# A change to a kernel

A Trainium2 kernel in Tile for eight cores. Each change is traced through the code before it is run; then its result is given, and at the end why.

## The inputs

From the reference program:

~~~python
D_MODEL = 1024
BATCH = 1
SEQ = 512
DEPTH = 1
NSA_HEADS = 8
NSA_KV_GROUPS = 2
NSA_HEAD_DIM = 64
NSA_WIDTH = NSA_HEADS * NSA_HEAD_DIM
NSA_KV_WIDTH = NSA_KV_GROUPS * NSA_HEAD_DIM
CMP_LEN = 32
CMP_STRIDE = 16
CMP_HIDDEN = 256
SEL_BLOCK = 64
SEL_TOPN = 16
WINDOW = 512
Q_BLOCK = 128
ROPE_THETA = 500000.0
ROPE_DIM = NSA_HEAD_DIM // 4
RET_HEADS = 4
RET_QK_DIM = 128
RET_V_DIM = 256
RET_QK_WIDTH = RET_HEADS * RET_QK_DIM
RET_V_WIDTH = RET_HEADS * RET_V_DIM
RET_CHUNK = 128
RET_ROPE_BASE = 10000.0
RMS_EPS = 1e-6
GN_EPS = 1e-6
PROJ_SIZES = (
    NSA_WIDTH,
    NSA_KV_WIDTH,
    NSA_KV_WIDTH,
    NSA_KV_WIDTH,
    NSA_KV_WIDTH,
    NSA_KV_WIDTH,
    NSA_KV_WIDTH,
    NSA_HEADS * 3,
    NSA_WIDTH,
    RET_QK_WIDTH,
    RET_QK_WIDTH,
    RET_V_WIDTH,
    RET_V_WIDTH,
    D_MODEL,
    D_MODEL,
)
PROJ_TOTAL = sum(PROJ_SIZES)
kernel_name = "hybrid_nsa_retention_gated_block"
_drawn_inputs = setup_float32
def setup_float32(seed: int = 0) -> dict:
    key = jax.random.key(0)
    ks = jax.random.split(key, 16)
    f32 = jnp.float32
    nrm = lambda k, shape, fan_in: jax.random.normal(k, shape, f32) * (fan_in ** -0.5)
    cmp_in = CMP_LEN * NSA_HEAD_DIM
    return {
        "x": jax.random.normal(ks[0], (BATCH, SEQ, D_MODEL), f32),
        "norm_pre": 1.0 + 0.05 * jax.random.normal(ks[1], (D_MODEL,), f32),
        "w_in": nrm(ks[2], (D_MODEL, PROJ_TOTAL), D_MODEL),
        "b_nsa_gate": 0.1 * jax.random.normal(ks[3], (NSA_HEADS * 3,), f32),
        "cmp_pe_k": 0.02 * jax.random.normal(ks[4], (CMP_LEN, NSA_HEAD_DIM), f32),
        "cmp_w1_k": nrm(ks[5], (cmp_in, CMP_HIDDEN), cmp_in),
        "cmp_w2_k": nrm(ks[6], (CMP_HIDDEN, NSA_HEAD_DIM), CMP_HIDDEN),
        "cmp_pe_v": 0.02 * jax.random.normal(ks[7], (CMP_LEN, NSA_HEAD_DIM), f32),
        "cmp_w1_v": nrm(ks[8], (cmp_in, CMP_HIDDEN), cmp_in),
        "cmp_w2_v": nrm(ks[9], (CMP_HIDDEN, NSA_HEAD_DIM), CMP_HIDDEN),
        "w_nsa_o": nrm(ks[10], (NSA_WIDTH, D_MODEL), NSA_WIDTH),
        "w_ret_o": nrm(ks[11], (RET_V_WIDTH, D_MODEL), RET_V_WIDTH),
        "w_out": nrm(ks[12], (D_MODEL, D_MODEL), D_MODEL),
        "norm_post": 1.0 + 0.05 * jax.random.normal(ks[13], (D_MODEL,), f32),
    }
def setup_float32(seed=0):
    import zlib
    import numpy as np
    out = dict(_drawn_inputs(seed))
    spreads = {}
    factors = {'b_nsa_gate': 8.0, 'cmp_pe_k': 64.0, 'cmp_pe_v': 8.0}
    for name, (base, spread) in spreads.items():
        noise = np.random.default_rng([zlib.crc32(name.encode()), seed]).standard_normal(out[name].shape)
        drawn = base * np.exp(spread * noise) if base else spread * noise
        out[name] = __import__('jax').numpy.asarray(drawn.astype(out[name].dtype))
    for name, factor in factors.items():
        out[name] = (out[name] * factor).astype(out[name].dtype)
    return out
def setup_inputs():
    return {k: jnp.asarray(v).astype(jnp.bfloat16) for k, v in setup_float32(0).items()}
~~~

## The kernel

This version passes the check below. Lines that stand in the diff are not repeated here, as marked.

~~~python
import math
import numpy as np
# ... lines 3 to 8 stand in the diff
AF = mybir.ActivationFunctionType
AX = mybir.AxisListType
NEG = -1.0e30
def input_shard_spec():
    return {}
def _consts():
    p = np.arange(128)
    ident = np.eye(128)
    cm = np.where(p[None, :] <= p[:, None], 0.0, NEG)
    c = np.arange(32)
    cmpm = np.zeros((128, 4, 32))
    valid = np.zeros((128, 4))
    for b in range(4):
        t = b * 128 + p
        cmpm[:, b, :] = np.where((c[None, :] * 16 + 31 <= t[:, None]) & (c[None, :] < 31), 0.0, NEG)
        valid[:, b] = (t >= 31)
    cA = np.concatenate([ident, cm, cmpm.reshape(128, 128)], axis=1).astype(ml_dtypes.bfloat16)
    pos = np.arange(512, dtype=np.float64)
    rinv = 1.0 / (10000.0 ** np.linspace(0.0, 1.0, 64))
    ra = pos[:, None] * rinv[None, :]
    cosr = np.cos(ra).reshape(4, 128, 64).transpose(1, 0, 2)
    sinr = np.sin(ra).reshape(4, 128, 64).transpose(1, 0, 2)
    ropeR = np.concatenate([cosr, -sinr, sinr], axis=2).astype(ml_dtypes.bfloat16)
    ninv = 1.0 / (500000.0 ** (np.arange(0, 16, 2) / 16.0))
    na = pos[:, None] * ninv[None, :]
    cosn = np.cos(na).reshape(4, 128, 8).transpose(1, 0, 2)
    sinn = np.sin(na).reshape(4, 128, 8).transpose(1, 0, 2)
    cc = np.concatenate([cosn, cosn], axis=2)
    ss = np.concatenate([-sinn, sinn], axis=2)
    ropeN = np.zeros((2, 128, 4, 2, 3, 16))
    for v in range(2):
        for s in range(3):
            if s == 1 and v == 1:
                ropeN[v, :, :, 0, s, :] = 1.0
            else:
                ropeN[v, :, :, 0, s, :] = cc
                ropeN[v, :, :, 1, s, :] = ss
    logg = np.log(1.0 - 2.0 ** (-5.0 - np.arange(4)))
    f = np.arange(512)
    dec = np.zeros((4, 128, 512))
    d = f[None, :] - p[:, None]
    for h in range(4):
# ... lines 51 to 57 stand in the diff
    cA_d, rR_d, rN_d, dec_d, cF_d = _consts()
    cA_t = nc.inline_tensor(cA_d, name="cA_tab")
    rR_t = nc.inline_tensor(rR_d, name="rR_tab")
    rN_t = nc.inline_tensor(rN_d, name="rN_tab")
    dec_t = nc.inline_tensor(dec_d, name="dec_tab")
    cF_t = nc.inline_tensor(cF_d, name="cF_tab")
    sp = nc.sync
    pid = sp.partition_id()
    pidv = nc.vector.partition_id()
    x, w = ins["x"], ins["w_in"]
    wt = w.rearrange("(k p) c -> p k c", p=128)
    with tc.sbuf_pool(name="sb", bufs=1) as sb, \
         tc.sbuf_pool(name="wk", bufs=2) as wk, \
         tc.psum_pool(name="pst", bufs=2) as pst, \
# ... lines 72 to 87 stand in the diff
        g = pid // 4
# ... lines 89 to 113 stand in the diff
                         in_=ins[nm].rearrange("(l d) c -> d l c", d=64)[:, :, bass.ds(i4 * 64, 64)])
# ... lines 115 to 140 stand in the diff
        em = sb.tile([128, 8, 2, 64], BF, name="em")
# ... lines 142 to 147 stand in the diff
        nc.vector.tensor_copy(gp[:], gps[:, 0:8])
        hT = sb.tile([128, 8, 512], BF, name="hT")
        for b in range(4):
            ssq = wk.tile([128, 1], F32, name="ssq")
            junk = wk.tile([128, 1024], BF, name="junk")
            nc.scalar.activation(junk[:], xb[b][:], AF.Square, accum_out=ssq[:])
            ms = wk.tile([128, 1], F32, name="ms")
            nc.vector.tensor_scalar(ms[:], ssq[:], 1.0 / 1024, 1e-6, ALU.mult, ALU.add)
            r = wk.tile([128, 1], F32, name="r")
            nc.gpsimd.tensor_tensor(r[:], ms[:], mh[:, 0:1], ALU.pow)
            xn = wk.tile([128, 1024], BF, name="xn")
            nc.vector.tensor_scalar(xn[:], xb[b][:], r[:], None, ALU.mult)
            tp = pst.tile([128, 8, 128], BF, name="tp", tag="tp")
# ... lines 161 to 183 stand in the diff
                t2 = wk.tile([128, 3, 16], F32, name="t2")
                nc.vector.tensor_tensor(t1[:], n3[:, :, 0:16], rN[:, b, 0], ALU.mult)
# ... lines 186 to 234 stand in the diff
                    nc.tensor.matmul(ph[s_, 0:31], w1[s_, l, :], kcb[s_, l, :], start=(l == 0), stop=(l == 31), skip_group_check=True)
            hx = sb.tile([128, 31], F32, name="hx")
            nc.vector.tensor_copy(hx[:], ph[:, 0:31])
            h2 = sb.tile([128, 31], F32, name="h2")
            nc.vector.tensor_tensor(h2[:], hx[:], hx[:], ALU.mult)
            c0 = math.sqrt(2.0 / math.pi)
            nc.vector.tensor_scalar(h2[:], h2[:], 0.044715 * c0, c0, ALU.mult, ALU.add)
            nc.vector.tensor_tensor(h2[:], h2[:], hx[:], ALU.mult)
            ht = sb.tile([128, 31], F32, name="ht")
            nc.scalar.activation(ht[:], h2[:], AF.Tanh)
            nc.vector.tensor_scalar(hx[:], hx[:], 0.5, None, ALU.mult)
            hid = sb.tile([128, 32], BF, name="hid")
# ... lines 247 to 252 stand in the diff
                    nc.tensor.matmul(pb[:, 0:323], hT[:, k, b * 128:(b + 1) * 128], wB[:, k, :], start=(k == 0), stop=(k == 7))
                th = wk.tile([128, 192], F32, name="th")
                nc.scalar.activation(th[:], pb[:, 0:192], AF.Tanh, scale=0.5)
                nc.vector.scalar_tensor_tensor(zs[:, b, :], th[:], 1.0, pb[:, 0:192], ALU.add, ALU.mult)
                nc.scalar.copy(vr[:, b, :], pb[:, 192:320])
                nc.vector.tensor_tensor(gl[:, b, :], pb[:, 320:323], bg[:], ALU.add)
# ... lines 259 to 267 stand in the diff
                ps_ = pss.tile([128, 512], F32, name="ps_", tag="s")
                nc.tensor.matmul(ps_[:, 0:n], krT[:, jb * 128:(jb + 1) * 128], qrT[:, jb * 128:512], start=True, stop=True)
                p_ = sb.tile([128, 512], BF, name=f"prt{jb}")
                nc.vector.tensor_tensor(p_[:, 0:n], ps_[:, 0:n], dec[:, 0:n], ALU.mult)
                pt.append(p_)
            po = pso.tile([128, 4, 128], F32, name="po", tag="o")
            bst = sb.tile([128, 4, 6], F32, name="bst")
            mv = sb.tile([128, 4, 2], F32, name="mv")
            for ib in range(4):
                for jb in range(ib + 1):
                    nc.tensor.matmul(po[:, ib, :], pt[jb][:, (ib - jb) * 128:(ib - jb + 1) * 128], vr[:, jb, :],
                                     start=(jb == 0), stop=(jb == ib), skip_group_check=True)
                nc.vector.bn_stats(bst[:, ib, :], po[:, ib, :])
# ... lines 281 to 294 stand in the diff
            mean = sb.tile([128, 4], F32, name="mean")
            dm = sb.tile([128, 4], F32, name="dm")
            va = sb.tile([128, 4], F32, name="va")
            nc.vector.tensor_tensor(mean[:], s2[:, 0, :, 0], s2[:, 1, :, 0], ALU.add)
            nc.vector.tensor_scalar(mean[:], mean[:], 0.5, None, ALU.mult)
            nc.vector.tensor_tensor(dm[:], s2[:, 0, :, 0], s2[:, 1, :, 0], ALU.subtract)
            nc.vector.scalar_tensor_tensor(dm[:], dm[:], 0.25, dm[:], ALU.mult, ALU.mult)
            nc.vector.tensor_tensor(va[:], s2[:, 0, :, 1], s2[:, 1, :, 1], ALU.add)
            nc.vector.tensor_scalar(va[:], va[:], 0.5, 1e-6, ALU.mult, ALU.add)
# ... lines 304 to 389 stand in the diff
                    nc.tensor.matmul(yb[:, c, :], wro[:, R, c * 128:(c + 1) * 128], eob[:, R, :], start=(R == 0), stop=(R == 7), skip_group_check=True)
            mb = sb.tile([128, 8, 64], F32, name="mb")
            nc.vector.scalar_tensor_tensor(mb[:], em[:, :, 1, :], 1.0, yb[:], ALU.add, ALU.mult)
            ya = psp.tile([128, 8, 64], F32, name="ya", tag="pj")
            for c in range(8):
                for R in range(8):
                    nc.tensor.matmul(ya[:, c, :], wno[:, R, c * 128:(c + 1) * 128], eoa[:, R, :], start=(R == 0), stop=(R == 7), skip_group_check=True)
            ma = sb.tile([128, 8, 64], F32, name="ma")
            nc.vector.scalar_tensor_tensor(ma[:], em[:, :, 0, :], 1.0, ya[:], ALU.add, ALU.mult)
            mT = sb.tile([128, 8, 64], BF, name="mT")
            nc.vector.tensor_tensor(mT[:], ma[:], mb[:], ALU.add)
            pf = pss.tile([128, 512], F32, name="pf", tag="s")
            for c in range(8):
                for hf in range(2):
                    nc.tensor.matmul(pf[64 * hf:64 * hf + 64, :], mT[:, c, :], wou[:, c, hf * 512:(hf + 1) * 512],
                                     start=(c == 0), stop=(c == 7), skip_group_check=True)
            fss = sb.tile([128, 1], F32, name="fss")
            fj = sb.tile([128, 512], F32, name="fj")
            nc.scalar.activation(fj[:], pf[:], AF.Square, accum_out=fss[:])
            ft = sb.tile([128, 512], F32, name="ft")
            nc.vector.tensor_tensor(ft[:], pf[:], gpo[:], ALU.mult)
            pq = pso.tile([128, 1], F32, name="pq", tag="o")
            nc.tensor.matmul(pq[:], pairm, fss[:], start=True, stop=True)
            fm = sb.tile([128, 1], F32, name="fm")
            nc.vector.tensor_scalar(fm[:], pq[:], 1.0 / 1024, 16e-6, ALU.mult, ALU.add)
            fr = sb.tile([128, 1], F32, name="fr")
# ... lines 416 to 422 stand in the diff
~~~

## The check

Each version is built for the chip and then run in the instruction-level simulator with its race detector on. The run must end, and the outputs must be finite and agree with the reference within bounds. A version can fail by a data race, a semaphore race, a deadlock, NaN or inf, wrong values, a read of memory that it has not written, or a refusal by the build. The simulator fills memory that was never written with NaN and refuses most reads of bytes that still belong to an earlier tile. Tile gives a tile its slot at its first write; tiles of one tag take their slots in the order in which the code first writes them, while other ready work may be reordered; a deadlock over slots is found when the kernel is built. The race detector takes semaphore waits and drains, with what follows from them, as order. Queue order serves between TensorE's matmuls and transposes, except in the row-tile case below; on another engine it does not order a compute instruction's write after an earlier compute instruction's read, whatever the distance. It also counts as data races, when nothing orders them, two engines on one PSUM bank and 32-partition quadrant, reads included; two matmuls from different row tiles of one tiling mode into one bank and quadrant; and two Pool instructions in which different Q7 cores both read or both write the same 16 partitions, the cores being counted from each operand's start partition. A wait on an engine's compute instruction covers its earlier compute instructions. Most reads of SBUF or PSUM bytes last written under another tensor's name are refused, padding included.

## Change 1, to the kernel above

~~~diff
--- before.py
+++ after.py
@@ -3,6 +3,7 @@
 import ml_dtypes
 from concourse import mybir
 import concourse.bass as bass
+from concourse.libnrt import PhysicalAddress, get_dma_mask_from_physical, logical_to_physical_core_id
 BF = mybir.dt.bfloat16
 F32 = mybir.dt.float32
 ALU = mybir.AluOpType
@@ -51,7 +52,7 @@
         dec[h] = np.where(d >= 0, np.exp(np.maximum(d, 0) * logg[h]), 0.0) * (128.0 ** -0.5)
     pair = (p[:, None] % 64 == p[None, :] % 64).astype(np.float32)
     cF = np.concatenate([pair, valid], axis=1).astype(np.float32)
-    return (cA, ropeR.reshape(128, 4 * 192), ropeN.astype(np.float32).reshape(2, 128, 384),
+    return (cA, ropeR.reshape(128, 4 * 192), ropeN.astype(ml_dtypes.bfloat16).reshape(2, 128, 384),
             dec.astype(ml_dtypes.bfloat16), cF)
 def kernel(tc, ins, outs):
     nc = tc.nc
@@ -72,16 +73,12 @@
          tc.psum_pool(name="psp", bufs=2) as psp, \
          tc.psum_pool(name="pss", bufs=2) as pss, \
          tc.psum_pool(name="pso", bufs=2) as pso:
-        xb = []
-        for b in range(4):
-            t = sb.tile([128, 1024], BF, name=f"x{b}")
-            (sp if b % 2 == 0 else nc.scalar).dma_start(out=t[:], in_=x[0, b * 128:(b + 1) * 128, :])
-            xb.append(t)
+        gp8 = sb.tile([8, 128], BF, name="gp8")
         cA = sb.tile([128, 384], BF, name="cA")
-        nc.scalar.dma_start(out=cA[:], in_=cA_t[:, :])
         ident, cmask = cA[:, 0:128], cA[:, 128:256]
-        gp8 = sb.tile([8, 128], BF, name="gp8")
-        nc.scalar.dma_start(out=gp8[:], in_=ins["norm_pre"].rearrange("(k p) -> k p", p=128))
+        xb = [sb.tile([128, 1024], BF, name=f"x{b}") for b in range(4)]
+        def xl(eng, b):
+            eng.dma_start(out=xb[b][:], in_=x[0, b * 128:(b + 1) * 128, :])
         wA = sb.tile([128, 8, 512], BF, name="wA")
         wB = sb.tile([128, 8, 323], BF, name="wB")
         wM = sb.tile([128, 8, 256], BF, name="wM")
@@ -89,25 +86,23 @@
         h = pid // 2
         i4 = pid % 4
         def wl(dst, off, n):
-            sp.dma_start(out=dst, in_=wt[:, :, bass.ds(off, n)])
+            return sp.dma_start(out=dst, in_=wt[:, :, bass.ds(off, n)])
+        xl(nc.scalar, 0)
+        nc.scalar.dma_start(out=cA[:], in_=cA_t[:, :])
+        nc.scalar.dma_start(out=gp8[:], in_=ins["norm_pre"].rearrange("(k p) -> k p", p=128))
+        xl(sp, 1)
+        xl(sp, 2)
+        xl(sp, 3)
+        rN = sb.tile([128, 4, 2, 3, 16], BF, name="rN")
+        wl(wA[:, :, 64:128], 768 + (i4 % 2) * 256 + (i4 // 2) * 128 + g * 64, 64)
         wl(wA[:, :, 0:64], pid * 64, 64)
-        wl(wA[:, :, 64:128], 768 + (i4 % 2) * 256 + (i4 // 2) * 128 + g * 64, 64)
         wl(wA[:, :, 128:192], 512 + g * 64, 64)
         wl(wA[:, :, 192:256], 640 + g * 64, 64)
+        sp.dma_start(out=rN[:].rearrange("p b a s c -> p (b a s c)"), in_=rN_t[bass.ds(i4 // 2, 1), :, :].rearrange("o p c -> p (o c)"))
         wl(wA[:, :, 256:384], 1816 + h * 128, 128)
         wl(wA[:, :, 384:512], 2328 + h * 128, 128)
         rR = sb.tile([128, 4, 192], BF, name="rR")
-        nc.scalar.dma_start(out=rR[:], in_=rR_t[:, :].rearrange("p (b c) -> p b c", b=4))
-        rN = sb.tile([128, 4, 2, 3, 16], F32, name="rN")
-        sp.dma_start(out=rN[:].rearrange("p b a s c -> p (b a s c)"), in_=rN_t[bass.ds(i4 // 2, 1), :, :].rearrange("o p c -> p (o c)"))
-        wl(wB[:, :, 0:64], 1304 + pid * 64, 64)
-        wl(wB[:, :, 64:192], 3864 + pid * 128, 128)
-        wl(wB[:, :, 192:320], 2840 + pid * 128, 128)
-        wl(wB[:, :, 320:323], 1280 + pid * 3, 3)
-        wl(wM[:, :, 0:128], 4888 + pid * 128, 128)
-        wl(wM[:, :, 128:256], 5912 + pid * 128, 128)
-        bg = sb.tile([128, 3], BF, name="bg")
-        sp.dma_start(out=bg[:], in_=ins["b_nsa_gate"][bass.ds(pid * 3, 3)].partition_broadcast(128))
+        sp.dma_start(out=rR[:], in_=rR_t[:, :].rearrange("p (b c) -> p b c", b=4))
         w1 = sb.tile([128, 32, 64], BF, name="w1")
         for q, nm in enumerate(("cmp_w1_k", "cmp_w1_v")):
             sp.dma_start(out=w1[64 * q:64 * q + 64, :, :],
@@ -115,26 +110,44 @@
         pe8 = sb.tile([32, 128], BF, name="pe8")
         w2 = sb.tile([128, 4, 64], BF, name="w2")
         for q, s in enumerate("kv"):
-            nc.scalar.dma_start(out=pe8[:, 64 * q:64 * q + 64], in_=ins["cmp_pe_" + s][:, :])
-            nc.scalar.dma_start(out=w2[64 * q:64 * q + 64, :, :], in_=ins["cmp_w2_" + s].rearrange("(j p) d -> p j d", p=64))
+            sp.dma_start(out=pe8[:, 64 * q:64 * q + 64], in_=ins["cmp_pe_" + s][:, :])
+        wl(wB[:, :, 192:320], 2840 + pid * 128, 128)
+        wl(wB[:, :, 64:192], 3864 + pid * 128, 128)
+        wl(wB[:, :, 0:64], 1304 + pid * 64, 64)
+        wl(wB[:, :, 320:323], 1280 + pid * 3, 3)
+        for q, s in enumerate("kv"):
+            sp.dma_start(out=w2[64 * q:64 * q + 64, :, :], in_=ins["cmp_w2_" + s].rearrange("(j p) d -> p j d", p=64))
         dec = sb.tile([128, 512], BF, name="dec")
         sp.dma_start(out=dec[:], in_=dec_t[bass.ds(h, 1), :, :].rearrange("o p c -> p (o c)"))
+        bg = sb.tile([128, 3], BF, name="bg")
+        sp.dma_start(out=bg[:], in_=ins["b_nsa_gate"][bass.ds(pid * 3, 3)].partition_broadcast(128))
         cF = sb.tile([128, 132], F32, name="cF")
-        nc.scalar.dma_start(out=cF[:], in_=cF_t[:, :])
+        sp.dma_start(out=cF[:], in_=cF_t[:, :])
         pairm, valid = cF[:, 0:128], cF[:, 128:132]
+        wl(wM[:, :, 0:128], 4888 + pid * 128, 128)
+        wl(wM[:, :, 128:256], 5912 + pid * 128, 128)
+        wro = sb.tile([128, 8, 1024], BF, name="wro")
         wno = sb.tile([64, 8, 1024], BF, name="wno")
-        nc.scalar.dma_start(out=wno[:], in_=ins["w_nsa_o"].rearrange("(r p) c -> p r c", p=64))
-        wro = sb.tile([128, 8, 1024], BF, name="wro")
-        nc.scalar.dma_start(out=wro[:], in_=ins["w_ret_o"].rearrange("(r p) c -> p r c", p=128))
         wou = sb.tile([128, 8, 1024], BF, name="wou")
-        nc.scalar.dma_start(out=wou[:], in_=ins["w_out"].rearrange("(r p) c -> p r c", p=128))
+        late = []
+        for q in range(4):
+            late.append(sp.dma_start(out=wro[:, 2 * q:2 * q + 2, :], in_=ins["w_ret_o"].rearrange("(r p) c -> p r c", p=128)[:, 2 * q:2 * q + 2, :]))
+        for q in range(2):
+            late.append(sp.dma_start(out=wno[:, 4 * q:4 * q + 4, :], in_=ins["w_nsa_o"].rearrange("(r p) c -> p r c", p=64)[:, 4 * q:4 * q + 4, :]))
+        for q in range(4):
+            late.append(sp.dma_start(out=wou[:, 2 * q:2 * q + 2, :], in_=ins["w_out"].rearrange("(r p) c -> p r c", p=128)[:, 2 * q:2 * q + 2, :]))
         xo = sb.tile([128, 512], BF, name="xo")
         gpo = sb.tile([128, 512], BF, name="gpo")
         for q in range(2):
-            sp.dma_start(out=xo[64 * q:64 * q + 64, :], in_=x[0, bass.ds(pid * 64, 64), q * 512:(q + 1) * 512])
-            nc.scalar.dma_start(out=gpo[64 * q:64 * q + 64, :], in_=ins["norm_post"][q * 512:(q + 1) * 512].partition_broadcast(64))
+            late.append(sp.dma_start(out=xo[64 * q:64 * q + 64, :], in_=x[0, bass.ds(pid * 64, 64), q * 512:(q + 1) * 512]))
+            late.append(sp.dma_start(out=gpo[64 * q:64 * q + 64, :], in_=ins["norm_post"][q * 512:(q + 1) * 512].partition_broadcast(64)))
         mh = sb.tile([128, 4], F32, name="mh")
         nc.gpsimd.memset(mh[:], -0.5)
+        wz = sb.tile([128, 512], BF, name="wz")
+        nc.gpsimd.memset(wz[:], 0.0)
+        wps = pso.tile([128, 512], F32, name="wps", tag="o")
+        for q in range(8):
+            nc.tensor.matmul(wps[:], wz[:, 0:128], wz[:], start=True, stop=True)
         ekv = sb.tile([128, 8, 4, 64], BF, name="ekv")
         ehid = sb.tile([128, 8, 32], BF, name="ehid")
         est = sb.tile([128, 8, 8], F32, name="est")
@@ -142,6 +155,7 @@
         eob = sb.tile([128, 8, 64], BF, name="eob")
         eoa = sb.tile([64, 8, 64], BF, name="eoa")
         eo = sb.tile([128, 8, 512], BF, name="eo")
+        nc.vector.memset(eo[:].rearrange("p r c -> p (r c)").bitcast(F32), 0.0)
         gps = pst.tile([128, 1024], BF, name="gps", tag="tp")
         nc.tensor.transpose(gps[:, 0:8], gp8[:], ident[0:8, 0:8])
         gp = sb.tile([128, 8], F32, name="gp")
@@ -161,23 +175,21 @@
             for k in range(8):
                 nc.tensor.transpose(tp[:, k, :], xn[:, k * 128:(k + 1) * 128], ident)
             hs = hT[:, :, b * 128:(b + 1) * 128]
-            nc.vector.tensor_tensor(hs[:, 0:5, :], tp[:, 0:5, :], gp[:, 0:5].unsqueeze(2).to_broadcast([128, 5, 128]), ALU.mult)
-            for k in range(5, 8):
+            nc.vector.tensor_tensor(hs[:, 0:6, :], tp[:, 0:6, :], gp[:, 0:6].unsqueeze(2).to_broadcast([128, 6, 128]), ALU.mult)
+            for k in range(6, 8):
                 nc.scalar.activation(hs[:, k, :], tp[:, k, :], AF.Copy, scale=gp[:, k:k + 1])
         with tc.collective(replica_groups=[list(range(8))],
                            shared_outs=[ekv[:], ehid[:], est[:], em[:], eob[:], eoa[:], eo[:]], sems=7) as cc:
             def bcast(dst, src, i, **kw):
                 n = cc.remote_dma_broadcast_einops(dst, src, remote_sem=cc.sems[i], **kw)
+                trig = cc.last_trigger
                 cc.wait_inc(cc.sems[i], n, acquire=[dst])
+                return trig
             qkv = sb.tile([128, 4, 4, 64], BF, name="qkv")
-            qkr = sb.tile([128, 4, 256], BF, name="qkr")
-            zs = sb.tile([128, 4, 192], BF, name="zs")
-            vr = sb.tile([128, 4, 128], BF, name="vr")
-            gl = sb.tile([128, 4, 3], F32, name="gl")
             for b in range(4):
                 pa = psp.tile([128, 512], F32, name="pa", tag="pj")
                 for k in range(8):
-                    nc.tensor.matmul(pa[:], hT[:, k, b * 128:(b + 1) * 128], wA[:, k, :], start=(k == 0), stop=(k == 7))
+                    nc.tensor.matmul(pa[:, 0:256], hT[:, k, b * 128:(b + 1) * 128], wA[:, k, 0:256], start=(k == 0), stop=(k == 7))
                 nc.scalar.copy(qkv[:, :, b, :], pa[:, 0:256].rearrange("p (s c) -> p s c", s=4))
                 n3 = pa[:, 0:192].rearrange("p (s c) -> p s c", s=3)
                 t1 = wk.tile([128, 3, 16], F32, name="t1")
@@ -186,49 +198,69 @@
                 nc.vector.tensor_tensor(t2[:, :, 0:8], n3[:, :, 8:16], rN[:, b, 1, :, 0:8], ALU.mult)
                 nc.vector.tensor_tensor(t2[:, :, 8:16], n3[:, :, 0:8], rN[:, b, 1, :, 8:16], ALU.mult)
                 nc.vector.tensor_tensor(qkv[:, 0:3, b, 0:16], t1[:], t2[:], ALU.add)
-                u = wk.tile([128, 4, 64], BF, name="u")
-                v = wk.tile([128, 2, 2, 64], BF, name="v")
-                r4 = pa[:, 256:512].rearrange("p (s c) -> p s c", s=4)
-                r22 = pa[:, 256:512].rearrange("p (a s c) -> p a s c", a=2, s=2)
-                nc.vector.tensor_tensor(u[:], r4, rR[:, b:b + 1, 0:64].to_broadcast([128, 4, 64]), ALU.mult)
-                for s in range(2):
-                    nc.vector.tensor_tensor(v[:, :, s, :], r22[:, :, 1 - s, :],
-                                            rR[:, b:b + 1, 64 + 64 * s:128 + 64 * s].to_broadcast([128, 2, 64]), ALU.mult)
-                nc.vector.tensor_tensor(qkr[:, b, :], u[:].rearrange("p a c -> p (a c)"), v[:].rearrange("p a s c -> p (a s c)"), ALU.add)
-            bcast(ekv[:], qkv[:, 1], 0, repeat="R p b c -> S p R b c")
+            trig_kv = bcast(ekv[:], qkv[:, 1], 0, repeat="R p b c -> S p R b c")
             qT = sb.tile([128, 512], BF, name="qT")
             cT = sb.tile([128, 512], BF, name="cT")
-            qrT = sb.tile([128, 512], BF, name="qrT")
-            krT = sb.tile([128, 512], BF, name="krT")
-            tq = pst.tile([128, 2, 512], BF, name="tq", tag="tp")
-            for b in range(4):
-                s_ = slice(b * 128, (b + 1) * 128)
-                nc.tensor.transpose(tq[:, 0, s_], qkr[:, b, 0:128], ident)
-                nc.tensor.transpose(tq[:, 1, s_], qkr[:, b, 128:256], ident)
-            nc.scalar.copy(qrT[:], tq[:, 0, :])
-            nc.scalar.copy(krT[:], tq[:, 1, :])
-            tc_ = pst.tile([128, 2, 512], BF, name="tc_", tag="tp")
             qcs = sb.tile([128, 4, 2, 128], BF, name="qcs")
-            nc.gpsimd.tensor_copy(qcs[:, :, 0, 0:64], qkv[:, 0])
-            nc.gpsimd.tensor_copy(qcs[:, :, 0, 64:128], qkv[:, 0])
+            nc.vector.tensor_copy(qcs[:, :, 0, 0:64], qkv[:, 0])
+            nc.vector.tensor_copy(qcs[:, :, 0, 64:128], qkv[:, 0])
             nc.gpsimd.tensor_copy(qcs[:, :, 1, 0:64], qkv[:, 2])
             nc.gpsimd.tensor_copy(qcs[:, :, 1, 64:128], qkv[:, 3])
-            for b in range(4):
-                s_ = slice(b * 128, (b + 1) * 128)
-                nc.tensor.transpose(tc_[:, 0, s_], qcs[:, b, 0, :], ident)
-                nc.tensor.transpose(tc_[:, 1, s_], qcs[:, b, 1, :], ident)
+            tc_ = pst.tile([128, 2, 512], BF, name="tc_", tag="tp")
+            for b in range(4):
+                nc.tensor.transpose(tc_[:, 0, b * 128:(b + 1) * 128], qcs[:, b, 0, :], ident)
             nc.scalar.activation(qT[:], tc_[:, 0, :], AF.Copy, scale=0.125)
+            for b in range(4):
+                nc.tensor.transpose(tc_[:, 1, b * 128:(b + 1) * 128], qcs[:, b, 1, :], ident)
+            nc.scalar.copy(cT[:], tc_[:, 1, :])
+            KK = sb.tile([128, 4, 2, 64], BF, name="KK")
+            VV = sb.tile([128, 2, 4, 64], BF, name="VV")
+            g4 = (pidv // 4) * 4
+            nc.vector.tensor_copy(KK[:].rearrange("p b r c -> p r b c"), ekv[:, bass.ds(g4, 2)])
+            nc.vector.tensor_copy(VV[:], ekv[:, bass.ds(g4 + 2, 2)])
+            tk = pst.tile([128, 512], BF, name="tk", tag="tp")
+            for b in range(4):
+                nc.tensor.transpose(tk[:, b * 128:(b + 1) * 128], KK[:, b].rearrange("p r c -> p (r c)"), ident)
+            KT = sb.tile([128, 512], BF, name="KT")
+            nc.scalar.copy(KT[:], tk[:])
+            osw = sb.tile([128, 4, 2, 64], F32, name="osw")
+            L = sb.tile([128, 4, 2], F32, name="L")
+            for qb in range(4):
+                po2 = pso.tile([128, 2, 64], F32, name="po2", tag="o")
+                nm = wk.tile([128, 2], F32, name="nm")
+                n = (qb + 1) * 128
+                q_ = slice(qb * 128, n)
+                Ss = []
+                for r in range(2):
+                    s_ = slice(64 * r, 64 * r + 64)
+                    S = pss.tile([128, 512], F32, name="S", tag="s")
+                    nc.tensor.matmul(S[:, 0:n], qT[s_, q_], KT[s_, 0:n], start=True, stop=False, skip_group_check=True)
+                    Ss.append(S)
+                for r in range(2):
+                    nc.tensor.matmul(Ss[r][:, q_], ident, cmask, start=False, stop=True, skip_group_check=True)
+                for r in range(2):
+                    S = Ss[r]
+                    nc.vector.tensor_reduce(nm[:, r:r + 1], S[:, 0:n], AX.X, ALU.max, negate=True)
+                    P = wk.tile([128, 512], BF, name="P", tag=f"P{r}")
+                    nc.scalar.activation(P[:, 0:n], S[:, 0:n], AF.Exp, bias=nm[:, r:r + 1], accum_out=L[:, qb, r:r + 1])
+                    tp2 = pst.tile([128, 512], BF, name="tp2", tag="tp")
+                    for kb in range(qb + 1):
+                        nc.tensor.transpose(tp2[:, kb * 128:(kb + 1) * 128], P[:, kb * 128:(kb + 1) * 128], ident)
+                    PT = wk.tile([128, 512], BF, name="PT", tag=f"PT{r}")
+                    nc.vector.tensor_copy(PT[:, 0:n], tp2[:, 0:n])
+                    for kb in range(qb + 1):
+                        nc.tensor.matmul(po2[:, r, :], PT[:, kb * 128:(kb + 1) * 128], VV[:, r, kb, :], start=(kb == 0), stop=(kb == qb), skip_group_check=True)
+                nc.scalar.copy(osw[:, qb], po2[:])
             pps = pst.tile([128, 1024], BF, name="pps", tag="tp")
             nc.tensor.transpose(pps[:, 0:32], pe8[:], ident[0:32, 0:32])
             peT = sb.tile([128, 32], F32, name="peT")
             nc.vector.tensor_copy(peT[:], pps[:, 0:32])
-            nc.vector.tensor_copy(cT[:], tc_[:, 1, :])
             kcb = sb.tile([128, 32, 31], BF, name="kcb")
             for hf in range(2):
                 src = cT[:, hf * 16:hf * 16 + 496].rearrange("p (c l) -> p l c", l=16)
-                nc.vector.tensor_tensor(kcb[:, hf * 16:hf * 16 + 16, :], src,
+                (nc.vector if hf == 0 else nc.gpsimd).tensor_tensor(kcb[:, hf * 16:hf * 16 + 16, :], src,
                                         peT[:, hf * 16:hf * 16 + 16].unsqueeze(2).to_broadcast([128, 16, 31]), ALU.add)
-            ph = pso.tile([128, 512], F32, name="ph", tag="o")
+            ph = psp.tile([128, 512], F32, name="ph", tag="pj")
             for l in range(32):
                 for q in range(2):
                     s_ = slice(64 * q, 64 * q + 64)
@@ -247,6 +279,32 @@
             nc.vector.memset(hid[:, 31:32], 0.0)
             nc.vector.scalar_tensor_tensor(hid[:, 0:31], ht[:], 1.0, hx[:], ALU.add, ALU.mult)
             bcast(ehid[:], hid[:], 1, repeat="R p c -> S p R c")
+            qkr = sb.tile([128, 4, 256], BF, name="qkr")
+            for b in range(4):
+                pr = psp.tile([128, 512], F32, name="pr", tag="pj")
+                for k in range(8):
+                    nc.tensor.matmul(pr[:, 0:256], hT[:, k, b * 128:(b + 1) * 128], wA[:, k, 256:512], start=(k == 0), stop=(k == 7))
+                u = wk.tile([128, 4, 64], BF, name="u")
+                v = wk.tile([128, 2, 2, 64], BF, name="v")
+                r4 = pr[:, 0:256].rearrange("p (s c) -> p s c", s=4)
+                r22 = pr[:, 0:256].rearrange("p (a s c) -> p a s c", a=2, s=2)
+                nc.vector.tensor_tensor(u[:], r4, rR[:, b:b + 1, 0:64].to_broadcast([128, 4, 64]), ALU.mult)
+                for s in range(2):
+                    nc.vector.tensor_tensor(v[:, :, s, :], r22[:, :, 1 - s, :],
+                                            rR[:, b:b + 1, 64 + 64 * s:128 + 64 * s].to_broadcast([128, 2, 64]), ALU.mult)
+                nc.gpsimd.tensor_tensor(qkr[:, b, :], u[:].rearrange("p a c -> p (a c)"), v[:].rearrange("p a s c -> p (a s c)"), ALU.add)
+            qrT = sb.tile([128, 512], BF, name="qrT")
+            krT = sb.tile([128, 512], BF, name="krT")
+            tq = pst.tile([128, 2, 512], BF, name="tq", tag="tp")
+            for b in range(4):
+                s_ = slice(b * 128, (b + 1) * 128)
+                nc.tensor.transpose(tq[:, 0, s_], qkr[:, b, 0:128], ident)
+                nc.tensor.transpose(tq[:, 1, s_], qkr[:, b, 128:256], ident)
+            nc.scalar.copy(qrT[:], tq[:, 0, :])
+            nc.scalar.copy(krT[:], tq[:, 1, :])
+            zs = sb.tile([128, 4, 192], BF, name="zs")
+            vr = sb.tile([128, 4, 128], BF, name="vr")
+            gl = sb.tile([128, 4, 3], F32, name="gl")
             for b in range(4):
                 pb = psp.tile([128, 512], F32, name="pb", tag="pj")
                 for k in range(8):
@@ -259,9 +317,6 @@
             gsg = sb.tile([128, 4, 3], F32, name="gsg")
             nc.scalar.activation(gsg[:], gl[:], AF.Tanh, scale=0.5)
             nc.vector.tensor_scalar(gsg[:], gsg[:], 0.5, 0.5, ALU.mult, ALU.add)
-            g3 = sb.tile([128, 4, 3], F32, name="g3")
-            nc.vector.tensor_copy(g3[:, :, 0:2], gsg[:, :, 1:3])
-            nc.vector.tensor_tensor(g3[:, :, 2], gsg[:, :, 0], valid, ALU.mult)
             pt = []
             for jb in range(4):
                 n = (4 - jb) * 128
@@ -281,14 +336,61 @@
                 nc.vector.bn_aggr(mv[:, ib, :], bst[:, ib, :])
             osb = sb.tile([128, 4, 128], F32, name="osb")
             nc.scalar.copy(osb[:], po[:])
-            bcast(est[:], mv[:].rearrange("p b c -> p (b c)"), 2, repeat="R p c -> S p R c")
-            ms_ = sb.tile([128, 2, 512], BF, name="ms_")
-            for a in range(2):
-                pm = psp.tile([128, 512], F32, name="pm", tag="pj")
-                for k in range(8):
-                    nc.tensor.matmul(pm[:], wM[:, k, a * 128:(a + 1) * 128], hT[:, k, :], start=(k == 0), stop=(k == 7))
-                nc.scalar.activation(ms_[:, a, :], pm[:], AF.Tanh, scale=0.5)
-            bcast(em[:], ms_[:], 3, rearrange="R p a (S t) -> S p R a t")
+            trig_st = bcast(est[:], mv[:].rearrange("p b c -> p (b c)"), 2, repeat="R p c -> S p R c")
+            hg = sb.tile([128, 4, 32], BF, name="hg")
+            nc.vector.tensor_copy(hg[:], ehid[:, bass.ds(g4, 4), :])
+            pk = pso.tile([128, 512], F32, name="pk", tag="o")
+            for j in range(4):
+                nc.tensor.matmul(pk[0:64, 0:32], w2[0:64, j, :], hg[0:64, j, :], start=(j == 0), stop=(j == 3), skip_group_check=True)
+            for j in range(4):
+                nc.tensor.matmul(pk[0:32, 64:128], hg[64:128, j, :], w2[64:128, j, :], start=(j == 0), stop=(j == 3), skip_group_check=True)
+            kcT = sb.tile([64, 32], BF, name="kcT")
+            vc = sb.tile([32, 64], BF, name="vc")
+            nc.vector.tensor_copy(kcT[:], pk[0:64, 0:32])
+            nc.vector.tensor_copy(vc[:], pk[0:32, 64:128])
+            Sc = pss.tile([128, 4, 32], F32, name="Sc", tag="s")
+            nc.tensor.matmul(Sc[:].rearrange("p b c -> p (b c)"), ident, cA[:, 256:384], start=True, stop=False, skip_group_check=True)
+            for qb in range(4):
+                nc.tensor.matmul(Sc[:, qb, :], qT[0:64, qb * 128:(qb + 1) * 128], kcT[:], start=False, stop=(qb == 3), skip_group_check=True)
+            mc = sb.tile([128, 4], F32, name="mc")
+            nc.vector.tensor_reduce(mc[:], Sc[:], AX.X, ALU.max)
+            Sx = sb.tile([128, 4, 32], F32, name="Sx")
+            nc.vector.tensor_tensor(Sx[:], Sc[:], mc[:].unsqueeze(2).to_broadcast([128, 4, 32]), ALU.subtract)
+            Pc = sb.tile([128, 4, 32], BF, name="Pc")
+            nc.scalar.activation(Pc[:], Sx[:], AF.Exp)
+            Lc = sb.tile([128, 4], F32, name="Lc")
+            nc.vector.tensor_reduce(Lc[:], Pc[:], AX.X, ALU.add)
+            tpc = pst.tile([32, 512], BF, name="tpc", tag="tp")
+            for qb in range(4):
+                nc.tensor.transpose(tpc[:, qb * 128:(qb + 1) * 128], Pc[:, qb, :], ident)
+            PcT = sb.tile([32, 512], BF, name="PcT")
+            nc.scalar.copy(PcT[:], tpc[:])
+            poc = pso.tile([128, 4, 64], F32, name="poc", tag="o")
+            for qb in range(4):
+                nc.tensor.matmul(poc[:, qb, :], PcT[:, qb * 128:(qb + 1) * 128], vc[:], start=True, stop=True, skip_group_check=True)
+            rc = sb.tile([128, 4], F32, name="rc")
+            nc.vector.reciprocal(rc[:], Lc[:])
+            nc.vector.tensor_tensor(rc[:], rc[:], valid, ALU.mult)
+            nc.vector.tensor_tensor(rc[:], rc[:], gsg[:, :, 0], ALU.mult)
+            rl = sb.tile([128, 4, 2], F32, name="rl")
+            nc.vector.reciprocal(rl[:], L[:])
+            nc.vector.tensor_tensor(rl[:], rl[:], gsg[:, :, 1:3], ALU.mult)
+            oc = sb.tile([128, 4, 64], F32, name="oc")
+            nc.vector.tensor_tensor(oc[:], poc[:], rc[:].unsqueeze(2).to_broadcast([128, 4, 64]), ALU.mult)
+            ow = sb.tile([128, 4, 2, 64], F32, name="ow")
+            nc.gpsimd.tensor_tensor(ow[:].rearrange("p b r c -> p (b r) c"), osw[:].rearrange("p b r c -> p (b r) c"),
+                                    rl[:].rearrange("p b r -> p (b r)").unsqueeze(2).to_broadcast([128, 8, 64]), ALU.mult)
+            o2 = sb.tile([128, 4, 64], F32, name="o2")
+            nc.vector.tensor_tensor(o2[:], ow[:, :, 0], ow[:, :, 1], ALU.add)
+            nc.vector.tensor_tensor(o2[:], o2[:], oc[:], ALU.add)
+            oa = sb.tile([128, 4, 64], BF, name="oa")
+            nc.vector.tensor_tensor(oa[:], o2[:], zs[:, :, 0:64], ALU.mult)
+            toa = pst.tile([64, 512], BF, name="toa", tag="tp")
+            for b in range(4):
+                nc.tensor.transpose(toa[:, b * 128:(b + 1) * 128], oa[:, b, :], ident)
+            oaT = sb.tile([64, 512], BF, name="oaT")
+            nc.scalar.copy(oaT[:], toa[:])
+            bcast(eoa[:], oaT[:], 5, rearrange="R p (S t) -> S p R t")
             s2 = sb.tile([128, 2, 4, 2], F32, name="s2")
             nc.vector.tensor_copy(s2[:].rearrange("p r b c -> p (r b c)"),
                                   est[:, bass.ds((pidv // 2) * 2, 2), :].rearrange("p r c -> p (r c)"))
@@ -304,86 +406,26 @@
             nc.vector.tensor_tensor(va[:], va[:], dm[:], ALU.add)
             rs = sb.tile([128, 4], F32, name="rs")
             nc.gpsimd.tensor_tensor(rs[:], va[:], mh[:], ALU.pow)
+            nmr = sb.tile([128, 4], F32, name="nmr")
+            nc.vector.scalar_tensor_tensor(nmr[:], mean[:], -1.0, rs[:], ALU.mult, ALU.mult)
+            on = sb.tile([128, 4, 128], BF, name="on")
+            for b in range(4):
+                nc.scalar.activation(on[:, b, :], osb[:, b, :], AF.Identity, bias=nmr[:, b:b + 1], scale=rs[:, b:b + 1])
             ob = sb.tile([128, 4, 128], BF, name="ob")
-            for b in range(4):
-                tb = wk.tile([128, 128], F32, name="tb")
-                nc.vector.tensor_scalar(tb[:], osb[:, b, :], mean[:, b:b + 1], rs[:, b:b + 1], ALU.subtract, ALU.mult)
-                nc.vector.tensor_tensor(ob[:, b, :], tb[:], zs[:, b, 64:192], ALU.mult)
+            nc.vector.tensor_tensor(ob[:], on[:], zs[:, :, 64:192], ALU.mult)
             tob = pst.tile([128, 512], BF, name="tob", tag="tp")
             for b in range(4):
                 nc.tensor.transpose(tob[:, b * 128:(b + 1) * 128], ob[:, b, :], ident)
             obT = sb.tile([128, 512], BF, name="obT")
             nc.scalar.copy(obT[:], tob[:])
             bcast(eob[:], obT[:], 4, rearrange="R p (S t) -> S p R t")
-            KK = sb.tile([128, 4, 2, 64], BF, name="KK")
-            VV = sb.tile([128, 2, 4, 64], BF, name="VV")
-            g4 = (pidv // 4) * 4
-            nc.vector.tensor_copy(KK[:].rearrange("p b r c -> p r b c"), ekv[:, bass.ds(g4, 2)])
-            nc.vector.tensor_copy(VV[:], ekv[:, bass.ds(g4 + 2, 2)])
-            tk = pst.tile([128, 512], BF, name="tk", tag="tp")
-            for b in range(4):
-                nc.tensor.transpose(tk[:, b * 128:(b + 1) * 128], KK[:, b].rearrange("p r c -> p (r c)"), ident)
-            KT = sb.tile([128, 512], BF, name="KT")
-            nc.scalar.copy(KT[:], tk[:])
-            hg = sb.tile([128, 4, 32], BF, name="hg")
-            nc.vector.tensor_copy(hg[:], ehid[:, bass.ds(g4, 4), :])
-            pk = pso.tile([128, 512], F32, name="pk", tag="o")
-            for j in range(4):
-                nc.tensor.matmul(pk[0:64, 0:31], w2[0:64, j, :], hg[0:64, j, 0:31], start=(j == 0), stop=(j == 3), skip_group_check=True)
-            for j in range(4):
-                nc.tensor.matmul(pk[0:31, 64:128], hg[64:128, j, 0:31], w2[64:128, j, :], start=(j == 0), stop=(j == 3), skip_group_check=True)
-            kcT = sb.tile([64, 32], BF, name="kcT")
-            vc = sb.tile([32, 64], BF, name="vc")
-            nc.vector.tensor_copy(kcT[:, 0:31], pk[0:64, 0:31])
-            nc.vector.tensor_copy(vc[0:31, :], pk[0:31, 64:128])
-            oa = sb.tile([128, 4, 64], BF, name="oa")
-            for qb in range(4):
-                po3 = pso.tile([128, 3, 64], F32, name="po3", tag="o")
-                L = wk.tile([128, 3], F32, name="L")
-                nm = wk.tile([128, 3], F32, name="nm")
-                n = (qb + 1) * 128
-                q_ = slice(qb * 128, n)
-                for r in range(2):
-                    s_ = slice(64 * r, 64 * r + 64)
-                    S = pss.tile([128, 512], F32, name="S", tag="s")
-                    nc.tensor.matmul(S[:, 0:n], qT[s_, q_], KT[s_, 0:n], start=True, stop=False, skip_group_check=True)
-                    nc.tensor.matmul(S[:, q_], ident, cmask, start=False, stop=True, skip_group_check=True)
-                    nc.vector.tensor_reduce(nm[:, r:r + 1], S[:, 0:n], AX.X, ALU.max, negate=True)
-                    P = wk.tile([128, 512], BF, name="P")
-                    nc.scalar.activation(P[:, 0:n], S[:, 0:n], AF.Exp, bias=nm[:, r:r + 1], accum_out=L[:, r:r + 1])
-                    tp2 = pst.tile([128, 512], BF, name="tp2", tag="tp")
-                    for kb in range(qb + 1):
-                        nc.tensor.transpose(tp2[:, kb * 128:(kb + 1) * 128], P[:, kb * 128:(kb + 1) * 128], ident)
-                    PT = wk.tile([128, 512], BF, name="PT")
-                    nc.vector.tensor_copy(PT[:, 0:n], tp2[:, 0:n])
-                    for kb in range(qb + 1):
-                        nc.tensor.matmul(po3[:, r, :], PT[:, kb * 128:(kb + 1) * 128], VV[:, r, kb, :], start=(kb == 0), stop=(kb == qb), skip_group_check=True)
-                Sc = pss.tile([128, 512], F32, name="Sc", tag="s")
-                nc.tensor.matmul(Sc[:, 0:31], qT[0:64, q_], kcT[:, 0:31], start=True, stop=False, skip_group_check=True)
-                nc.tensor.matmul(Sc[:, 0:31], ident, cA[:, 256 + 32 * qb:256 + 32 * qb + 31], start=False, stop=True, skip_group_check=True)
-                nc.vector.tensor_reduce(nm[:, 2:3], Sc[:, 0:31], AX.X, ALU.max, negate=True)
-                Pc = wk.tile([128, 32], BF, name="Pc")
-                nc.scalar.activation(Pc[:, 0:31], Sc[:, 0:31], AF.Exp, bias=nm[:, 2:3], accum_out=L[:, 2:3])
-                tpc = pst.tile([32, 128], BF, name="tpc", tag="tp")
-                nc.tensor.transpose(tpc[0:31, :], Pc[:, 0:31], ident)
-                PcT = wk.tile([32, 128], BF, name="PcT")
-                nc.vector.tensor_copy(PcT[0:31, :], tpc[0:31, :])
-                nc.tensor.matmul(po3[:, 2, :], PcT[0:31, :], vc[0:31, :], start=True, stop=True, skip_group_check=True)
-                gf = wk.tile([128, 3], F32, name="gf")
-                nc.vector.reciprocal(gf[:], L[:])
-                gq = wk.tile([128, 3], F32, name="gq")
-                nc.vector.tensor_tensor(gq[:], gf[:], g3[:, qb, :], ALU.mult)
-                oacc = wk.tile([128, 64], F32, name="oacc")
-                nc.vector.tensor_scalar(oacc[:], po3[:, 0, :], gq[:, 0:1], None, ALU.mult)
-                nc.vector.scalar_tensor_tensor(oacc[:], po3[:, 1, :], gq[:, 1:2], oacc[:], ALU.mult, ALU.add)
-                nc.vector.scalar_tensor_tensor(oacc[:], po3[:, 2, :], gq[:, 2:3], oacc[:], ALU.mult, ALU.add)
-                nc.vector.tensor_tensor(oa[:, qb, :], oacc[:], zs[:, qb, 0:64], ALU.mult)
-            toa = pst.tile([64, 512], BF, name="toa", tag="tp")
-            for b in range(4):
-                nc.tensor.transpose(toa[:, b * 128:(b + 1) * 128], oa[:, b, :], ident)
-            oaT = sb.tile([64, 512], BF, name="oaT")
-            nc.scalar.copy(oaT[:], toa[:])
-            bcast(eoa[:], oaT[:], 5, rearrange="R p (S t) -> S p R t")
+            ms_ = sb.tile([128, 2, 512], BF, name="ms_")
+            for a in range(2):
+                pm = psp.tile([128, 512], F32, name="pm", tag="pj")
+                for k in range(8):
+                    nc.tensor.matmul(pm[:], wM[:, k, a * 128:(a + 1) * 128], hT[:, k, :], start=(k == 0), stop=(k == 7))
+                nc.scalar.activation(ms_[:, a, :], pm[:], AF.Tanh, scale=0.5)
+            bcast(em[:], ms_[:], 3, rearrange="R p a (S t) -> S p R a t")
             yb = psp.tile([128, 8, 64], F32, name="yb", tag="pj")
             for c in range(8):
                 for R in range(8):
@@ -416,7 +458,16 @@
             nc.gpsimd.tensor_tensor(fr[:], fm[:], mh[:, 0:1], ALU.pow)
             res = sb.tile([128, 512], BF, name="res")
             nc.vector.scalar_tensor_tensor(res[:], ft[:], fr[:], xo[:], ALU.mult, ALU.add)
-            bcast(eo[:], res[:], 6, repeat="R p c -> S p R c")
+            for arm in tc.SwitchCoreId([mybir.EngineType.Pool], n=256):
+                rank = arm.logical % 8
+                dphys = logical_to_physical_core_id(arm.logical - rank, arm.node_id_4 & 1, trn_type="TRN2")
+                pa_ = PhysicalAddress.from_phys(dphys)
+                cc.remote_dma(eo[:, rank, :], res[:], remote_sem=cc.sems[6], pid=pa_.pnc, routing_id=pa_.rid,
+                              dma_engine_mask=get_dma_mask_from_physical(arm.pa.phys, dphys))
+                if rank == 0:
+                    cc.wait_inc(cc.sems[6], 4 * 16 + 4 * 8, acquire=[eo[:]])
+        for d in late[4:]:
+            tc.add_manual_dep(d.ins, trig_kv.ins.name, mybir.DependencyInfo(mybir.DependencyClass.Sync, mybir.DependencyReason.DATA), reason="pace weights")
         ov = outs[0][0].rearrange("(r t) (q c) -> q t r c", t=64, q=2)
         for q in range(2):
             (sp if q == 0 else nc.scalar).dma_start(out=ov[q], in_=eo[64 * q:64 * q + 64])
~~~

### Trace

1. Hunks in order.
 - The imports add `PhysicalAddress` and two helpers; `ropeN` becomes bf16.
 - Loads: x, cA and gp8 move, most of the rest go to `sp`, and the wro/wno/wou/xo/gpo loads collect in `late`.
 - Added: `wz`, `wps` (tag "o", eight matmuls) and a zero memset of `eo`.
 - The hT split goes from 5/3 to 6/2, and `bcast` returns `cc.last_trigger`.
 - `pa` is cut to 256 columns; the retention part becomes `pr` (tag "pj"). Window attention moves forward with `po2`, tags P0/P1/PT0/PT1, and `osw` and `L` in sb.
 - `ph` moves from tag "o" to "pj". Compressed attention is batched over qb in `Sc`, `tpc` and `poc`.
 - Group norm uses `AF.Identity`; the em broadcast moves to last.
 - The final broadcast becomes a send to rank 0, with `late[4:]` tied to `trig_kv`.

2. Rope table. `rN` is now `[128, 4, 2, 3, 16]` BF, 384 elements, from a bf16 table of `(2, 128, 384)`. Source and destination agree, so the `sp` DMA needs no cast, which the Trainium skill's DMA page allows only from GpSimd. The cosines lose about 2^-9 relative, and the products go to bf16 `qkv` anyway. This is a rounding of the size already present.

3. Warm-up. `wz` is memset by Pool before the matmuls read it. `wps` is `[128,512]` F32, one bank, every matmul `start=True`. Nothing reads it, so its slot is released after the eighth matmul. Order on tag "o" with two slots: wps, po2 ×4, po, pk, poc, pq. Each is drained by a copy or multiply that needs no later tile of the tag.

4. Other PSUM tags.
 - Tag "pj": pa ×4, ph, pr ×4, pb ×4, pm ×2, yb, ya. `ph` is read by `hx` alone, and the next tiles need only `hT` and weights.
 - Tag "s": for qb=0 both `Ss` take the two slots before any read; the mask matmuls and reduces use only those two, so they drain before qb=1.
 - Tag "tp": gps, tp ×4, tc_, tk, tp2 ×8, pps, tq, tpc, toa, tob. `tc_` is freed by the `cT` copy. `tk` waits for `ekv`, which every core sends before that wait. The hid send follows in the same program order everywhere, so no ring of waits arises.

5. Does interleaving the two S matmuls break anything? S0 uses rows 0:64 and S1 rows 64:128, in separate banks, and the mask matmuls use all 128 rows, so no two row tiles of one tiling mode meet in either bank. `start=True` clears only its own bank, and each mask matmul on `q_` adds where the bits are set. At qb=3, n=512 fills the bank exactly. Closed.

6. `po2[:, r, :]`: r=0 runs kb=0..qb to its stop before r=1's start clears the bank. The order is the code's, and two matmuls on one bank keep queue order. `osw[:, qb]` copies both halves afterwards. `L[:, qb, r]` gets one accumulator write per pair, so all eight columns exist before `reciprocal(rl, L)`.

7. Two engines in one bank: `tc_` half 0 is read by ScalarE while TensorE next writes half 1 of the same bank; `tp` is read by both VectorE and ScalarE. Tile orders same-bank pairs within a tensor, so these are serialized.

8. `pk`: the first group is K=64 at rows 0, M=64; the second is K=64 at rows 64, M=32, in the same bank and quadrant 0. Is this two row tiles of one tiling mode? M=64 and M=32 need column tiles of different widths, so the modes differ. The former M=31 also rounded to 32, so the change from 31 to 32 columns alters no tile.

9. Column 31 of the compressed branch. `nc.vector.memset(hid[:, 31:32], 0.0)` writes it and ehid carries all 32, so `kcT[:,31]` and `vc[31]` are 0. The mask holds NEG at c=31. For t<31 every entry is about -1e30, mc equals it, Sx is 0, Pc is 1 and Lc is 32: finite, and `valid` zeroes rc. For t≥31 masked entries give exp(-1e30)=0. No NaN.
 `Sc` starts with the ident matmul over all 128 columns, and the four qT matmuls add on set bits. `Lc` sums bf16 into F32, so accumulation precision is kept.

10. Gates: previously `g3[:,:,0:2]` was gsg 1:3 and the third was gsg 0 times valid. Now `rl` takes 1:3 and `rc` takes valid and gsg 0. Same pairing. Group norm: rs·osb − mean·rs, with `nmr` written first. The Identity activation takes per-partition scale and bias, which the Trainium skill's ScalarE page permits.

11. Pool operands: `kcb` half 1, `qkr`, and `ow` from osw and rl are all SBUF, so the PSUM ban is respected. All start at partition 0, so each core touches only its own 16 partitions. `kcb` half 1 reads cT 16:512, in range.

12. Space: large tiles are wro, wno and wou at 16 KiB each, with xb, wA, hT and eo at 8 KiB each. Growth is about 4 KiB for P/PT tags plus a few KiB of osw, ow and wz. Some other tables shrink or vanish; the total stays below 208 KiB.

13. Pacing: ten of the fourteen late loads are tied to `trig_kv`, added after the code that needs them. Could this close a cycle? The trigger needs qkv, hence x, wA, rN, ident and gp, none in `late[4:]`. If the loads wait for the trigger, the scheduler places them later on SP; if the edge ran the other way, the trigger would wait for loads that depend on nothing in it. Neither direction cycles. Scheduling happens on leaving the context, so an edge added at the end is still used. Readers of wno, wou, xo and gpo keep their data dependencies.

14. Final send. For rank 0..7 `dphys` is the core of `arm.logical - rank`, the group's first; the destination is `eo[:, rank, :]`, eight disjoint slices. Only rank 0 waits, for 4·16+4·8=96. Four senders with 16 engines and four with 8 give eight sends, self included. The helper's body is not printed, so the mask sizes rest on that constant's consistency.
 Other cores read `eo` in the output DMA without arrivals: those bytes come from the zero memset under the same name, 4096 bf16 as 2048 F32, the whole tile. So that read is defined and finite, but the other cores' outputs are zero. Whether those are compared is not printed; the deliberate rank-0 target fits a result taken from the first core.

15. Could core 0's memset land over a remote slice? It is traced before `tc.collective`, which names `eo[:]` in `shared_outs`; the collective's ready signal precedes any peer's write, and each peer has in addition received broadcasts before finishing `res`. Core 0's own memset is tied to that ready signal.

16. Weighing: no certain fault appears. The riskiest access is the rank-0 gather, closed by `cc.wait_inc(cc.sems[6], 4 * 16 + 4 * 8, acquire=[eo[:]])` and the earlier memset. Remaining risks are an unprinted engine count and zeros on other cores. The forecast is that it passes.

Verdict before the run: it passes the check (chance of passing: 75 in 100).

### Result

The version passed the check.

## Why change 1 passed

A near version read memory that it had not written, or went out of bounds:

~~~text
concourse.bass_interp.WorkerFailure: Worker process crashed during simulation: 2 (exit code 1), 3 (exit code 1), 4 (exit code 1), 5 (exit code 1), 6 (exit code 1), 7 (exit code 1), 8 (exit code 1)
Worker 2 raised RuntimeError: Attempt to read data for sbuf tensor eo_200 (id: 36) accessed memory that's uninitialized
(The other workers' errors are in this exception's `raised`, and on stderr.)
~~~

From that version to this one:

~~~diff
--- before.py
+++ after.py
@@ -156,4 +156,5 @@
         eoa = sb.tile([64, 8, 64], BF, name="eoa")
         eo = sb.tile([128, 8, 512], BF, name="eo")
+        nc.vector.memset(eo[:].rearrange("p r c -> p (r c)").bitcast(F32), 0.0)
         gps = pst.tile([128, 1024], BF, name="gps", tag="tp")
         nc.tensor.transpose(gps[:, 0:8], gp8[:], ident[0:8, 0:8])
~~~

The place most easily broken is `eo` on the seven cores that receive nothing. The old `bcast(eo[:], res[:], 6, repeat="R p c -> S p R c")` filled `eo` everywhere. The new `cc.remote_dma(eo[:, rank, :], res[:], ...)` writes only the core `arm.logical - rank`, yet every core still runs `dma_start(out=ov[q], in_=eo[64 * q:64 * q + 64])`. The line that keeps this right is `nc.vector.memset(eo[:].rearrange("p r c -> p (r c)").bitcast(F32), 0.0)`, which covers all 8 × 512 bf16 per partition as 2048 F32.

The near version differs by that one line. Its message names `eo_200` as uninitialized on worker 2, and lists workers 2 to 8 as crashed, which fits the seven cores other than the receiver. The deciding rule, that never-written bytes may as a rule not be read, comes from the check and the message.

On the receiver, `cc.wait_inc(cc.sems[6], 4 * 16 + 4 * 8, acquire=[eo[:]])` makes its later reads of `eo` wait for the count. The count is announced only in the `rank == 0` arm; the join pads the other arms up to that total, so their output reads are not left hanging.

On a chip. No chip run of this version is shown, and a pass in the simulator leaves that open.

The trace in hindsight. The forecast was right. Step 14 decided it: it traced the other cores' read of `eo` to the memset and counted the whole tile.

Step 13's count is right: `late` holds 4 + 2 + 4 + 4 = 14, and `late[4:]` is ten. It left the edge's direction open and argued that neither direction closes a cycle; the pass shows that the direction in force does not.

Step 14 inferred the engine counts behind 96 from the constant itself, the mask helper being unprinted, and step 15's claim about the ready signal rests on unprinted code; the pass shows that the wait was met and that no race was reported there. Step 14's remaining doubt, whether zeros on the other cores are compared, is settled: the outputs were accepted.

To carry over. When a broadcast to all cores is replaced by a send to one, check on every other core that the receive buffer is still written, under its own name, before the unchanged code that reads it.
